# A change to a kernel

A Trainium2 kernel in raw Bass. Each change is traced through the code before it is run; then its result is given, and at the end why.

## The inputs

From the reference program:

~~~python
D_MODEL = 2048
BATCH = 1
SEQ = 256
DEPTH = 2
CHUNK = 64
EPS = 1e-6
D_MIX = D_MODEL
D_LRU = D_MIX // 2
LRU_BLOCKS = 16
LRU_BLOCK = D_LRU // LRU_BLOCKS
CONV_WIDTH = 4
LRU_C = 8.0
HEAD_DIM = 64
N_Q_HEADS = (D_MIX - D_LRU) // HEAD_DIM
N_KV_HEADS = 2
Q_PER_KV = N_Q_HEADS // N_KV_HEADS
Q_DIM = N_Q_HEADS * HEAD_DIM
KV_DIM = N_KV_HEADS * HEAD_DIM
IN_COLS = 2 * D_LRU + Q_DIM + 2 * KV_DIM
WINDOW = 128
WINDOW_CHUNKS = WINDOW // CHUNK
S5_GROUP = 16
S5_GROUPS = D_MODEL // S5_GROUP
S5_STATE = 64
D_FF = 4 * D_MODEL
N_EVEN = (DEPTH + 1) // 2
N_ODD = DEPTH // 2
NEG_INF = -1e30
kernel_name = "hybrid_rglru_swa_sink_s5_trunk"
~~~

The reference program's inputs, by name, type and shape:

~~~text
x: float32 [1, 256, 2048]
mix_norm_e: float32 [1, 2048]
w_in_e: float32 [1, 2048, 3328]
conv_w: float32 [1, 4, 1024]
conv_b: float32 [1, 1024]
lru_wa: float32 [1, 16, 64, 64]
lru_ba: float32 [1, 1024]
lru_wx: float32 [1, 16, 64, 64]
lru_bx: float32 [1, 1024]
lru_lambda: float32 [1, 1024]
q_gain: float32 [1, 64]
k_gain: float32 [1, 64]
sinks: float32 [1, 16]
w_out_e: float32 [1, 2048, 2048]
mix_norm_o: float32 [1, 2048]
s5_lam_re: float32 [1, 128, 64]
s5_lam_im: float32 [1, 128, 64]
s5_log_step: float32 [1, 128]
s5_b_re: float32 [1, 128, 64, 16]
s5_b_im: float32 [1, 128, 64, 16]
s5_c_re: float32 [1, 128, 16, 64]
s5_c_im: float32 [1, 128, 16, 64]
s5_d: float32 [1, 2048]
w_glu: float32 [1, 2048, 4096]
ffn_norm: float32 [2, 2048]
w_up: float32 [2, 2048, 8192]
w_down: float32 [2, 8192, 2048]
~~~

## The kernel

This version passes the check below. Parts that the changes do not touch are left out, as marked.

~~~python
from contextlib import ExitStack, contextmanager
import math
import concourse.bass as bass
from concourse import mybir
F32 = mybir.dt.float32
F32R = mybir.dt.float32r
ACT = mybir.ActivationFunctionType
ALU = mybir.AluOpType
AX = mybir.AxisListType
P = 128
D = 2048
L = 256
KC = D // P
EPS = 1e-6
DL = D // 2
LC = DL // P
NKV = 2
NH = 2 * LC + NKV
HD = 64
# ... lines 20 to 25 left out
UK = 4
NU = KC // UK
TW = 2 * P
# ... lines 29 to 44 left out
P_GT = P_XB + 4
P_OUT = P_GT + 4
# ... lines 47 to 51 left out
GATE0 = ATT0 + 2 * LC
G_MIX0, G_MIX1, G_FF0, G_FF1, C_D, C_CW, C_CB = 0, 16, 32, 48, 64, 80, 112
# ... lines 54 to 57 left out
class Tally:
    def __init__(self, sem, value=0):
        self.sem, self.start, self.count, self.seen = sem, value, 0, 0
# ... lines 61 to 66 left out
    def inc(self, ins):
        ins.then_inc(self.sem, 1)
        self.skip(1)
    def wait(self, eng, n=1):
        self.skip(n)
        eng.wait_ge(self.sem, self.value)
# ... lines 73 to 86 left out
def trunk_kernel(nc, x, mix_norm_e, w_in_e, conv_w, conv_b, lru_wa, lru_ba, lru_wx, lru_bx, lru_lambda,
                 q_gain, k_gain, sinks, w_out_e, mix_norm_o, s5_lam_re, s5_lam_im, s5_log_step,
                 s5_b_re, s5_b_im, s5_c_re, s5_c_im, s5_d, w_glu, ffn_norm, w_up, w_down, out):
    w_in, w_out, w_gl = w_in_e[0], w_out_e[0], w_glu[0]
    ctx = ExitStack()
    with ctx:
        def sb(name, shape, dt=F32, on=ctx):
            return on.enter_context(nc.sbuf_tensor(name, shape, dt))
        def sem(name):
            return ctx.enter_context(nc.semaphore(name))
# ... lines 97 to 103 left out
        with ExitStack() as o:
            xc = sb("xc", [P, LC, L], on=o)
            lr = sb("lr", [P, LC, L], on=o)
# ... lines 107 to 111 left out
        A2 = sb("A2", [P, KC, 2 * L], F32R)
        raw = sb("raw", [P, NU, UK, TW])
        Wh = sb("Wh", [P, NU, UK, TW], F32R)
        Wl = sb("Wl", [P, NU, UK, TW], F32R)
# ... lines 116 to 137 left out
        with ExitStack() as o:
            lt = sb("lt", [P, LC, L], on=o)
        qT = sb("qT", [P, LC, L])
        kvT = sb("kvT", [P, 2, L])
        with ExitStack() as o:
            li = sb("li", [P, LC, L], on=o)
        xb = sb("xb", [P, LC, L + 3])
        gT = sb("gT", [P, LC, L])
# ... lines 146 to 153 left out
        cross = sb("cross", [P, 2, 2, L])
# ... lines 155 to 176 left out
        ls = sb("ls", [P, 6, LC])
        am = sb("am", [P, 2, 6, NCH])
        ps = ctx.enter_context(nc.psum_tensor("ps", [P, 4, 512], F32))
        px = ctx.enter_context(nc.psum_tensor("px", [P, 4, 512], F32))
# ... lines 181 to 189 left out
        landed = [sem(f"landed{s}") for s in range(NU)]
# ... lines 191 to 202 left out
        lo_split = sem("lo_split")
        unit_done = sem("unit_done")
        crossed = sem("crossed")
        pair_read = sem("pair_read")
        hid_ready = sem("hid_ready")
        op_hi = sem("op_hi")
        a1_ready = sem("a1_ready")
        a2_ready = sem("a2_ready")
# ... lines 211 to 221 left out
        s5_exp = sem("s5_exp")
        s5_arg = sem("s5_arg")
        s5_small = sem("s5_small")
        lru_sp = sem("lru_sp")
        xb_ready = sem("xb_ready")
        g_ready = sem("g_ready")
# ... lines 228 to 233 stand in the diff
        lru_h = sem("lru_h")
        lru_y = sem("lru_y")
        qk_sq = sem("qk_sq")
        qk_sum = sem("qk_sum")
        qk_var = sem("qk_var")
        qk_root = sem("qk_root")
# ... lines 240 to 250 left out
        p_copied = sem("p_copied")
# ... lines 252 to 285 left out
        def steps_of(c):
            return slice(TPC * c, TPC * c + TPC)
        def win_bank():
            return px[:, 0, :]
        def ct_bank():
            return px[:, 2, 0:2 * HD].rearrange("p (k n) -> p k n", k=2)
        def k_bank():
            return px[:, 1, 0:HD].rearrange("p (t h) -> p t h", t=TPC)
        def v_bank():
            return px[:, 0, :].rearrange("p (t k n) -> p t k n", t=TPC, k=2)
        def y_bank():
            return px[:, 2, 0:L].rearrange("p (t n) -> p t n", t=TPC)
        def rho_bank():
            return px[:, 1, :].rearrange("p (t k n) -> p t k n", t=TPC, k=2)
        def g_bank():
            return px[:, 3, :].rearrange("p (t k n) -> p t k n", t=TPC, k=2)
        def glu_unit(u):
            s, h = divmod(u, 2)
            return s, (P_GLU + h) % 2
        def cos_of(c):
            return slot[:, c % NSLOT, S_COS:S_SIN].rearrange("p (t n) -> p t n", t=TPC).unsqueeze(2)\
                .to_broadcast([P, TPC, 2, NC4])
# ... lines 308 to 313 stand in the diff
            return px[:, half // 2, (half % 2) * L:(half % 2) * L + L]
        def out_before(j):
            return {6: range(5), 7: range(5, 6), 8: range(6, 8)}[j]
        def sum_bank(n):
            return px[:, 0 if n == 3 else 3, 0:L]
        def prepared_at(c):
# ... lines 320 to 322 left out
        def double_pairs(eng, n_pairs, body, *per_pair, first=0, last=0):
            for j in range(first):
                body(j, j % 2)
            mid = (n_pairs - first - last) // 2
            if mid:
                with trips(eng, mid, *per_pair) as i:
                    body(i * 2 + first, 0)
                    body(i * 2 + (first + 1), 1)
            for j in range(n_pairs - last, n_pairs):
                body(j, j % 2)
        @block.sync
        def _(sp):
            def load_pair(g, wide, row0, col0, turn=0):
                for s in range(NU):
                    if not (isinstance(g, int) and g == 0):
                        sp.wait_ge(lo_split, (g - 1) * NU + (s + 1))
                    src = wide[bass.ds(row0 + (s + turn) % NU * UK * P, UK * P), bass.ds(col0, TW)]
                    sp.dma_start(raw[:, s], src.rearrange("(c p) n -> p c n", p=P)).then_inc(landed[s], 16)
            def load_mlp(g0, layer, quarters=QTR):
                with sp.Fori(0, quarters) as q:
                    with sp.Fori(0, 8) as j:
                        load_pair(q * 16 + j + g0, w_up[layer], 0, q * D + j * TW)
                    with sp.Fori(0, 8) as j:
                        load_pair(q * 16 + j + (g0 + 8), w_down[layer], q * D, j * TW)
            def load_x(b):
                sp.dma_start(xin[:, :, bass.ts(b, 512)], x[0].rearrange("(a p) d -> p a d", p=P)[:, :, bass.ts(b, 512)])\
                    .then_inc(x_loaded[b], 16)
            def load_first(u):
                s, h = divmod(u, 2)
                if u >= NU:
                    sp.wait_ge(lo_split, u - NU + 1)
                src = w_in[s * UK * P:(s + 1) * UK * P, QKV0 + h * TW:QKV0 + (h + 1) * TW]
                sp.dma_start(raw[:, u % NU], src.rearrange("(c p) n -> p c n", p=P)).then_inc(landed[u % NU], 16)
# ... lines 356 to 363 left out
            for u in range(NU, 2 * NU):
                load_first(u)
            load_pair(P_Q + 2, w_in, 0, 2 * TW + QKV0)
            sp.wait_ge(zeroed, 1)
            for k, w in enumerate((lru_wa, lru_wx)):
                for h in range(2):
                    half = slice(64 * h, 64 * h + 64)
                    sp.dma_start(wax[half, k, :, half],
                                  w[0].rearrange("(c h) i j -> h i c j", h=2)[h]).then_inc(wax_loaded, 16)
# ... lines 373 to 380 stand in the diff
                load_pair(j + g, w_up[0], 0, j * TW + (QTR - 1) * D)
            for j in range(2):
                load_pair(g + 8 + j, w_down[0], (QTR - 1) * D, j * TW)
            sp.wait_ge(unit_done, (g + 8) * NU)
            def load_slot(c):
                if c >= NSLOT:
                    sp.wait_ge(s5_y, c - NSLOT + 1)
                sp.dma_start(slot[:, c % NSLOT, :], par_d[c]).then_inc(slot_loaded[c % NSLOT], 16)
            sp.wait_ge(kd_stored, 16)
            for j in range(2, 8):
                load_pair(g + 8 + j, w_down[0], (QTR - 1) * D, j * TW)
                if j - 2 < NSLOT:
                    load_slot(j - 2)
            def load_glu(u):
                s, h = divmod(u, 2)
                sp.wait_ge(lo_split, P_GLU * NU + u - NU + 1)
                src = w_gl[s * UK * P:(s + 1) * UK * P, h * D:h * D + TW]
                sp.dma_start(raw[:, u % NU], src.rearrange("(c p) n -> p c n", p=P)).then_inc(landed[u % NU], 16)
            def load_third(s):
                sp.wait_ge(lo_split, (P_GLU + 1) * NU + s + 1)
                src = w_gl[s * UK * P:(s + 1) * UK * P, TW:2 * TW]
                sp.dma_start(raw[:, s], src.rearrange("(c p) n -> p c n", p=P)).then_inc(landed[s], 16)
            for u in range(2 * NU):
                load_glu(u)
            for c in range(KC):
                sp.wait_ge(s5_ge, c + 1)
                sp.dma_start(y_d[c].rearrange("(t q) (j n) -> (q j) t n", t=TPC, j=CT), yb[:, c % 2])\
# ... lines 408 to 410 left out
                sp.wait_ge(y_stored[c % 2], 16 * (c // 2 + 1))
                if c >= 3:
                    sp.wait_ge(a2_ready, 48 + c - 2)
                sp.dma_start(yt[:, c % 3, :], y_d[c]).then_inc(y_loaded[c % 3], 16)
                if c in (12, 14):
                    load_third((c - 12) // 2)
            for s in range(2, NU):
                load_third(s)
            load_pair(P_GLU + 3, w_gl, 0, TW + D)
            with sp.Fori(2, 8) as j:
                for h in range(2):
                    load_pair(j * 2 + (h + P_GLU), w_gl, 0, j * TW + h * D)
            load_mlp(P_MLP1, 1)
            with sp.Fori(0, KC // 2) as i:
                sp.wait_ge(out_c, i + 1)
# ... lines 426 to 428 left out
            sp.wait_ge(out_stored, 16 * (KC // 2))
        @block.tensor
        def _(pe):
            mm = nc.tensor.matmul
            pe.wait_ge(consts, 1)
            pe.wait_ge(gain_loaded, 16)
            nc.tensor.transpose(px[:, 3, 0:KC], prow[0:KC, :], ident[0:KC, 0:KC]).then_inc(gain_t, 1)
# ... lines 436 to 445 left out
            def first_unit(u):
                s, h = divmod(u, 2)
                pe.wait_ge(lo_split, u + 1)
                pe.wait_ge(a1_ready, 2 * (s + 1))
                for t in range(2):
                    for c in range(UK):
                        k = s * UK + c
                        cols = slice(t * P, t * P + P)
                        wide = lambda: mm(ps[:, 2 * h + t, :], Wh[:, u % NU, c, cols], A1[:, k, :],
                                          start=(k == 0), stop=(k == KC - 1))
                        half = lambda: mm(ps[:, 2 * h + t, 0:L], Wl[:, u % NU, c, cols], A1[:, k, 0:L],
# ... lines 457 to 463 left out
                last.then_inc(unit_done, 1)
            def pair(g, d, A, ready=None, base=0, per_unit=0, turn=0, beside=None):
                b = 2 * d
                if not (isinstance(g, int) and g < 2):
                    pe.wait_ge(pair_read, g - 1)
                for s in range(NU):
                    pe.wait_ge(lo_split, g * NU + (s + 1))
                    if ready is not None:
                        pe.wait_ge(ready, base + per_unit * (s + 1))
                    for t in range(2):
                        for c in range(UK):
                            n = s * UK + c
                            k = (n + turn * UK) % KC
                            cols = slice(t * P, t * P + P)
                            wide = lambda: mm(ps[:, b + t, :], Wh[:, s, c, cols], A[:, k, :],
                                              start=(n == 0), stop=(n == KC - 1))
                            half = lambda: mm(ps[:, b + t, 0:L], Wl[:, s, c, cols], A[:, k, 0:L],
                                              start=False, stop=False)
                            if n == KC - 1:
                                half()
                                last = wide()
                            else:
                                wide()
                                last = half()
                    last.then_inc(unit_done, 1)
                    if beside:
                        beside(s)
            def channel_sum(n):
                pe.wait_ge(squared, 8 * n)
                mm(sum_bank(n), ones[:, :], ss[:, 0], start=True, stop=False)
                mm(sum_bank(n), ones[:, :], ss[:, 1], start=False, stop=True).then_inc(rms_sum, 1)
# ... lines 495 to 552 left out
            def scores(i):
# ... lines 554 to 558 left out
                for n in range(NCH):
                    for h in range(2):
                        half = slice(64 * h, 64 * h + 64)
# ... lines 562 to 566 left out
            def transpose_probs(i):
                pe.wait_ge(probs, i + 1)
                if i >= 1:
                    pe.wait_ge(p_copied, i)
# ... lines 571 to 574 left out
            def weigh_values(i):
                pe.wait_ge(p_copied, i + 1)
                if i >= 1:
                    pe.wait_ge(a2_ready, i)
                for n in range(NCH):
                    for h in range(2):
                        nk = P if n else CH
                        last = mm(px[64 * h:64 * h + 64, 3, n * CH:n * CH + CH],
# ... lines 583 to 585 left out
            def gates(c):
# ... lines 587 to 590 left out
                if c >= 2:
                    pe.wait_ge(gates_sg, c - 1)
                for k in range(2):
                    last = mm(px[:, c % 2, k * L:k * L + L], wax[:, k, c, :], xc[:, c, :], start=True, stop=True)
                last.then_inc(gates_mm, 1)
            def beside(n):
# ... lines 597 to 611 left out
                if not odd and 0 <= i < LC:
                    scores(i)
                if not odd and 0 <= i - 2 < LC:
                    transpose_probs(i - 2)
                if odd and 0 <= i - 2 < LC:
                    weigh_values(i - 2)
                if 0 <= n - GATE0 < LC:
# ... lines 619 to 626 stand in the diff
                if c >= 1:
                    pe.wait_ge(ct_ready, c)
                for k in range(2):
                    for g in range(2):
                        last = mm(ct_bank()[64 * g:64 * g + 64, k, :], craw[:, k, c, :], identg[:, g], start=True, stop=True)
                last.then_inc(ct_mm, 1)
            def s5_b_rows(c):
# ... lines 634 to 636 left out
                for t in range(TPC):
                    for k in range(2):
                        for g in range(2):
                            own = slice(64 * g, 64 * g + 64)
                            n = (2 * t + k) * HD
                            last = mm(win_bank()[own, n:n + HD], bp[own, c % 2, k, t].rearrange("p h j -> p (h j)"),
                                      ident[own, own], start=True, stop=True)
                last.then_inc(win_mm, 1)
            def s5_kernels(c):
# ... lines 646 to 648 left out
                for t in range(TPC):
                    for k in range(2):
                        for g in range(2):
                            own = slice(64 * g, 64 * g + 64)
                            last = mm(k_bank()[own, t, :], bp[own, c % 2, k, t].rearrange("p h j -> p (h j)"),
# ... lines 654 to 662 left out
            def mlp(g0, a1_at, a1_unit, a2_at, norm, last_hook=None, hook=None):
                def up(j, d, q=0, quarter0=True):
                    pair(q * 16 + j + g0, (g0 + d) % 2, A1, a1_ready, a1_at, a1_unit)
# ... lines 666 to 721 left out
            def glu_piece(n):
                u, t = divmod(n, 2)
                s, d = glu_unit(u)
                if n == 0:
                    pe.wait_ge(pair_read, P_GLU)
                if t == 0:
                    pe.wait_ge(lo_split, P_GLU * NU + u + 1)
                    pe.wait_ge(a2_ready, 48 + UK * (s + 1))
                for c in range(UK):
                    k = s * UK + c
                    cols = slice(t * P, t * P + P)
                    wide = lambda: mm(ps[:, 2 * d + t, :], Wh[:, u % NU, c, cols], A2[:, k, :],
                                      start=(k == 0), stop=(k == KC - 1))
                    half = lambda: mm(ps[:, 2 * d + t, 0:L], Wl[:, u % NU, c, cols], A2[:, k, 0:L],
# ... lines 736 to 742 left out
                if t == 1:
                    last.then_inc(unit_done, 1)
# ... lines 745 to 754 left out
            for n in range(9, 4 * NU):
                glu_piece(n)
            phase(P_GLU + 2, 14, A2)
            def frames_major(i):
# ... lines 759 to 761 left out
                for a in range(2):
                    for c in range(2):
                        last = nc.tensor.transpose(px[:, i % 2, (2 * a + c) * P:(2 * a + c + 1) * P],
# ... lines 765 to 772 left out
        def _(act):
            fn = nc.scalar.activation
            act.dma_start(prow[0:KC, :], mix_norm_e[0].rearrange("(c p) -> c p", p=P)).then_inc(gain_loaded, 16)
            hi = Tally(op_hi)
            xf = Tally(x_final)
            hid = Tally(hid_ready)
            var = Tally(rms_var)
            root = Tally(rms_root)
            gate = Tally(gated)
            act.preload_act_table(ACT.Copy)
            def split(g, s):
                act.wait_ge(landed[s], (g + 1) * 16)
# ... lines 785 to 792 stand in the diff
                        split(g + 1, s)
                        if beside:
                            beside(s)
                if before:
                    before()
                act.wait_ge(unit_done, (g + 1) * NU)
                cross_terms(d)
            def rms():
                act.preload_act_table(ACT.Sqrt)
                var.wait(act)
                root.inc(fn(rs[:, :], nv[:, :], ACT.Sqrt))
            def operand_from_x(j, col):
                xf.wait(act)
                for c in range(2):
                    last = fn(A1[:, bass.ds(j * 2 + c, 1), 0:L], xT[:, bass.ds(j * 2 + c, 1), :], ACT.Copy,
                              scale=gain(j * 2 + (col + c)))
                hi.inc(last)
            act.wait_ge(gain_ready, 1)
            for i in range(KC // 2):
                act.wait_ge(xt_done, i + 1)
                src = px[:, i % 3, :].rearrange("p (c t) -> p c t", c=2)
                fn(xT[:, 2 * i:2 * i + 2, :], src, ACT.Copy).then_inc(x_copied, 1)
                for c in range(2):
                    last = fn(A1[:, 2 * i + c, 0:L], src[:, c], ACT.Copy, scale=gain(G_MIX0 + 2 * i + c))
                hi.inc(last)
                if i % 2 == 1:
                    for u in (i - 1, i):
                        split(u // NU, u % NU)
            for a in range(2):
                if a:
                    act.wait_ge(x_squares, a)
                fn(la.rearrange("p c t -> p (c t)"), xin[:, a, :], ACT.Square, accum_out=xsq[:, a:a + 1]).then_inc(x_squares, 1)
            split(2, 0)
            split(2, 1)
            act.wait_ge(unit_done, 2 * NU - 1)
            cross_terms(0)
            split(2, 2)
            act.wait_ge(unit_done, 2 * NU)
            cross_terms(1)
            split(2, 3)
            rms()
            act.wait_ge(par_ready, 1)
            fn(s5w[:, 0, :], scol[:, 0:NT], ACT.Exp).then_inc(s5_exp, 1)
            pair(2, 0)
            act.wait_ge(s5_arg, 2)
            fn(s5w[:, 7, :], s5w[:, 1, :], ACT.Exp)
            fn(s5w[:, 8, :], s5w[:, 6, :], ACT.Tanh, scale=0.5)
            fn(ls[:, 1, :], ls[:, 0, :], ACT.Exp, scale=-1.0)
            fn(s5w[:, 4, :], s5w[:, 4, :], ACT.Sin)
            fn(s5w[:, 5, :], s5w[:, 5, :], ACT.Sin).then_inc(s5_exp, 1)
            pair(3, 1)
            pair(4, 0)
            def softmax_exp(i):
# ... lines 846 to 849 left out
                for n in range(NCH):
                    nk = P if n else CH
                    fn(pb[:, d, n, 0:nk], px[:, d, n * P:n * P + nk], ACT.Exp, bias=am[:, d, 1, n:n + 1],
                       scale=HD ** -0.5, accum_out=am[:, d, 2, n:n + 1])
                fn(am[:, d, 3, :], am[:, d, 1, :], ACT.Exp, bias=scol[:, NT + i:NT + i + 1]).then_inc(expd, 1)
            def copy_probs(i):
                d = i % 2
                act.wait_ge(p_t, i + 1)
                fn(pt[0:64, d, 0, :], px[0:64, 2, 0:P], ACT.Copy)
                fn(pt[:, d, 1:NCH, :], px[:, 2, P:NCH * P].rearrange("p (n q) -> p n q", n=NCH - 1), ACT.Copy)\
                    .then_inc(p_copied, 1)
            def attended(i):
                if i == 0:
# ... lines 863 to 868 stand in the diff
                fn(li[:, c], px[:, c % 2, L:2 * L], ACT.Sigmoid, bias=pcol2[:, C_BX + c:C_BX + c + 1])\
                    .then_inc(gates_sg, 1)
            def beside(n):
                if n == SLOT_ROOT:
                    act.wait_ge(qk_var, 1)
                    fn(root18[:, :], nv[0:NH, :], ACT.Sqrt).then_inc(qk_root, 1)
# ... lines 875 to 877 left out
                    act.dma_start(kd[0:64, 1, :], kvT[64:P, 0, :]).then_inc(kd_loaded, 16)
                i, odd = divmod(n - ATT0, 2)
                if odd and 0 <= i < LC:
                    softmax_exp(i)
                if not odd and 0 <= i - 2 < LC:
                    copy_probs(i - 2)
# ... lines 884 to 913 stand in the diff
                    fn(xin.rearrange("p a (i d) -> p a i d", i=8)[:, :, i, :],
                       px[:, i % 2, :].rearrange("p (a d) -> p a d", a=2), ACT.Copy).then_inc(out_c, 1)
            def mlp(g0, final, hook=None, last_hook=None):
                def up(j, d, q=0, quarter0=True, beside=None):
                    pair(q * 16 + j + g0, (g0 + d) % 2, beside=beside,
                         before=rms if quarter0 and isinstance(j, int) and j == 0 else None)
                    hid.wait(act)
                    c = (g0 + d) % 2
                    hi.inc(fn(A2[:, bass.ds(j * 2, 2), 0:L], cross[:, c], ACT.Copy))
                def down(j, d, q=0, nxt=True, beside=None):
                    pair(q * 16 + j + (g0 + 8), (g0 + d) % 2, nxt=nxt, beside=beside)
# ... lines 925 to 930 left out
                else:
                    double_pairs(act, 8, up, (hi, 2), (hid, 2), first=2)
                    double_pairs(act, 8, down)
                    with trips(act, QTR - 2, (hi, 8), (hid, 8)) as q:
                        double_pairs(act, 8, lambda j, d: up(j, d, q + 1, False), (hi, 2), (hid, 2))
                        double_pairs(act, 8, lambda j, d: down(j, d, q + 1))
                double_pairs(act, 8, lambda j, d: up(j, d, QTR - 1, False), (hi, 2), (hid, 2))
                xf.skip(8 * (QTR - 1))
# ... lines 939 to 942 left out
                else:
# ... lines 944 to 947 left out
                    double_pairs(act, 8, last_down, last=2)
                    store_frames(8)
            def s5_c_columns(c):
# ... lines 951 to 954 left out
                fn(ct[:, c % 2, 0].rearrange("p t h -> p (t h)"), ct_bank()[:, 0], ACT.Copy)
                fn(ct[:, c % 2, 1].rearrange("p t h -> p (t h)"), ct_bank()[:, 1], ACT.Copy, scale=-1.0)\
                    .then_inc(ct_ready, 1)
            def s5_b_rows(c):
# ... lines 959 to 961 left out
                fn(stg[:, c % 2, S_IN:S_OUT], win_bank(), ACT.Copy).then_inc(win_ready, 1)
# ... lines 963 to 967 left out
            def scaled_input(j, s):
                if j >= 1 and s == 2:
                    i, b = j - 1, (j - 1) % 2
                    xf.wait(act)
# ... lines 972 to 975 left out
                    for k in range(2):
                        last = fn(uc[:, b, k], xT[:, 2 * i + k, :].rearrange("p (n j) -> p j n", j=CT), ACT.Copy,
                                  scale=gain(G_MIX1 + 2 * i + k))
# ... lines 979 to 991 left out
            def s5_gelu(c):
# ... lines 993 to 995 left out
                fn(yb[:, c % 2], y_bank(), ACT.Gelu_apprx_tanh).then_inc(s5_ge, 1)
            def s5_high(c):
                act.wait_ge(y_loaded[c % 3], 16 * (c // 3 + 1))
                fn(A2[:, c, 0:L], yt[:, c % 3, :], ACT.Copy).then_inc(s5_hi, 1)
# ... lines 1000 to 1015 left out
            def glu_gate(j, c):
                act.wait_ge(pair_read, j + (P_GLU + 1))
                gate.inc(fn(cross[:, c], cross[:, c], ACT.Sigmoid))
                xf.wait(act)
                for k in range(2):
                    last = fn(A1[:, bass.ds(j + (k - 1), 1), 0:L], xT[:, bass.ds(j + (k - 1), 1), :], ACT.Copy,
                              scale=gain(j + (G_FF1 + k - 1)))
# ... lines 1023 to 1030 left out
            act.wait_ge(unit_done, (P_GLU + 2) * NU - 1)
            cross_terms(P_GLU % 2)
            split(P_GLU + 2, 2)
            act.wait_ge(unit_done, (P_GLU + 2) * NU)
# ... lines 1035 to 1042 left out
        def _(dve):
            tt, ts, stt = nc.vector.tensor_tensor, nc.vector.tensor_scalar, nc.vector.scalar_tensor_tensor
            seq = Tally(dve_seq)
            hi = Tally(op_hi)
# ... lines 1047 to 1049 left out
            def link(ins):
                seq.inc(ins)
                seq.again(dve)
            def split(g, s):
                dve.wait_ge(hi_split, g * NU + (s + 1))
                tt(Wl[:, s], raw[:, s], Wh[:, s].bitcast(F32), ALU.subtract).then_inc(lo_split, 1)
            def parameters():
# ... lines 1057 to 1066 left out
                link(ts(ls[:, 1, :], pcol2[:, C_LAM:C_LAM + LC], -1.0, None, ALU.mult))
                tt(ls[:, 0, :], ls[:, 1, :], pcol2[:, C_LAM:C_LAM + LC], ALU.max).then_inc(s5_arg, 1)
            dve.wait_ge(gain_t, 1)
            nc.vector.tensor_copy(pcol[:, 0:KC], px[:, 3, 0:KC]).then_inc(gain_ready, 1)
            dve.wait_ge(gain_ready, 1)
            for i in range(KC // 2):
                hi.wait(dve)
                dve.wait_ge(x_copied, i + 1)
                src = px[:, i % 3, :].rearrange("p (c t) -> p c t", c=2)
                for c in range(2):
                    k = 2 * i + c
                    last = stt(A1[:, k, L:2 * L], src[:, c], gain(G_MIX0 + k), A1[:, k, 0:L].bitcast(F32),
                               ALU.mult, ALU.subtract)
                last.then_inc(a1_ready, 1)
                if i % 2 == 1:
                    for u in (i - 1, i):
                        split(u // NU, u % NU)
            def inv_root(v, r, w, done=None):
# ... lines 1085 to 1088 left out
                if done is None:
# ... lines 1090 to 1092 left out
            def rms():
                sums.wait(dve)
                ts(nv[:, :], sum_bank(sums.value), 1.0 / D, EPS, ALU.mult, ALU.add).then_inc(rms_var, 1)
                root.wait(dve)
                inv_root(nv[:, :], rs[:, :], nw[:, :])
            rs2 = rs[:, :].unsqueeze(1).to_broadcast([P, 2, L])
            def pair(g, d, nxt=True, before=None, beside=None, dest=None):
                if nxt:
                    for s in range(NU):
                        split(g + 1, s)
                        if beside:
                            beside(s)
# ... lines 1105 to 1114 stand in the diff
                link(tt(dest, cross[:, d], rs2, ALU.mult))
            def residual(j, d):
                xs = xT[:, bass.ds(j * 2, 2), :]
                tt(xs, xs, cross[:, d], ALU.add).then_inc(x_final, 1)
            def operand_from_x(j, col):
                hi.wait(dve)
                for c in range(2):
                    k = bass.ds(j + c, 1)
                    last = stt(A1[:, k, L:2 * L], xT[:, k, :], gain(j + (col + c)), A1[:, k, 0:L].bitcast(F32),
                               ALU.mult, ALU.subtract)
                last.then_inc(a1_ready, 1)
# ... lines 1126 to 1130 left out
            S = [ls[:, k, :] for k in range(6)]
            def s5_arguments(part):
                if part == 0:
# ... lines 1134 to 1138 left out
                    for out_, turn in ((s2, 0.0), (c2, 0.25)):
                        link(ts(tmp, hb, TWO_PI_INV, turn, ALU.mult, ALU.add))
# ... lines 1141 to 1145 left out
                        link(ts(out_, out_, 2.0 * math.pi * turn, None, ALU.add))
# ... lines 1147 to 1150 left out
            def softplus(part):
# ... lines 1152 to 1160 left out
                if part == 1:
# ... lines 1162 to 1165 left out
                    ts(S[5], S[4], -1.0, None, ALU.mult).then_inc(lru_sp, 1)
# ... lines 1167 to 1215 left out
            def head_squares(j):
                if j >= 2:
                    dve.wait_ge(qk_sum, j - 1)
                for c in range(2 if j < 4 else 1):
                    src = qT[:, 2 * j + c] if j < 4 else kvT[:, 0]
# ... lines 1221 to 1223 left out
            for half in range(2):
                ts(sq[:, half, 0:P], ident[:, :], xsq[:, half:half + 1], None, ALU.mult).then_inc(squared, 4)
# ... lines 1226 to 1258 left out
            def attended(i):
                hi.wait(dve)
                tt(A2[:, LC + i, L:2 * L], px[:, 3, 0:L], A2[:, LC + i, 0:L].bitcast(F32), ALU.subtract)\
                    .then_inc(a2_ready, 1)
            def normed(i, half):
                return stt(qT[:, i], qT[:, i], pcol2[:, C_QG:C_QG + 1], wide_root(half), ALU.mult, ALU.mult)
            def beside(n):
# ... lines 1266 to 1269 left out
                if n == SLOT_SUM:
                    dve.wait_ge(qk_sum, 5)
                    ts(nv[0:NH, :], px[0:NH, 3, L:2 * L], 1.0 / HD, EPS, ALU.mult, ALU.add).then_inc(qk_var, 1)
                    dve.wait_ge(v_t, 1)
                    nc.vector.tensor_copy(vw[:, :, :], px[:, 2, 0:3 * P].rearrange("p (w n) -> p w n", w=3))\
# ... lines 1275 to 1293 left out
                    dve.wait_ge(qk_wide, 2)
                    normed(LC - 1, 7).then_inc(q_normed, 1)
                i, odd = divmod(n - ATT0, 2)
                if not odd and 0 <= i < LC:
                    softmax_max(i)
                if odd and 0 <= i - 1 < LC:
# ... lines 1300 to 1309 stand in the diff
                        dve.wait_ge(lru_a, c + 4)
                        link(tt(la[:, h], lr[:, h], lr[:, h], ALU.mult))
                        stt(lt[:, h], la[:, h], 1.0, lt[:, h], ALU.add, ALU.mult).then_inc(lru_m2, 1)
            for g in range(P_XB, P_OUT):
                j = g - P_XB
# ... lines 1315 to 1339 stand in the diff
                    pair(q * 16 + j + g0, c, beside=beside,
                         before=rms if quarter0 and isinstance(j, int) and j == 0 else None)
                    link(tt(cross[:, c], cross[:, c], rs2, ALU.mult))
                    stt(cross[:, c], cross[:, c], 0.0, cross[:, c], ALU.max, ALU.mult).then_inc(hid_ready, 1)
                    hi.wait(dve)
                    k = bass.ds(j * 2, 2)
                    tt(A2[:, k, L:2 * L], cross[:, c], A2[:, k, 0:L].bitcast(F32), ALU.subtract).then_inc(a2_ready, 1)
                def down(j, d, q=0, nxt=True, beside=None):
                    c = (g0 + d) % 2
                    pair(q * 16 + j + (g0 + 8), c, nxt=nxt, beside=beside)
                    residual(j, c)
# ... lines 1351 to 1356 left out
                else:
                    double_pairs(dve, 8, up, (hi, 2), (seq, 2), first=2)
                    double_pairs(dve, 8, down)
                    with trips(dve, QTR - 2, (hi, 8), (seq, 8)) as q:
                        double_pairs(dve, 8, lambda j, d: up(j, d, q + 1, False), (hi, 2), (seq, 2))
                        double_pairs(dve, 8, lambda j, d: down(j, d, q + 1))
                double_pairs(dve, 8, lambda j, d: up(j, d, QTR - 1, False), (hi, 2), (seq, 2))
                double_pairs(dve, 8, lambda j, d: down(j, d, QTR - 1,
# ... lines 1365 to 1409 left out
            def glu_gate(j, c):
                gate.wait(dve)
                link(tt(cross[:, c], cross[:, c], cross[:, 1 - c], ALU.mult))
                xs = xT[:, bass.ds(j - 1, 2), :].rearrange("p c (n i) -> p c i n", i=CT)
                tt(xs, xs, cross[:, c].rearrange("p c (i n) -> p c i n", i=CT), ALU.add).then_inc(x_final, 1)
# ... lines 1415 to 1432 left out
        def _(pool):
            tt = nc.gpsimd.tensor_tensor
            seq = Tally(pool_seq)
            xf = Tally(x_final)
            def link(ins):
                seq.inc(ins)
                seq.again(pool)
# ... lines 1440 to 1447 left out
            def rows(col, src, n):
                pool.dma_start(prow[col:col + n, :], src.rearrange("(c p) -> c p", p=P)).then_inc(par_loaded, 16)
            def rows2(col, src, n):
                pool.dma_start(prow2[col:col + n, :], src.rearrange("(c p) -> c p", p=P)).then_inc(par_loaded, 16)
# ... lines 1452 to 1461 left out
            for col, src in ((C_QG, q_gain), (C_KG, k_gain)):
                for h in range(2):
                    pool.dma_start(prow2[col:col + 1, h * HD:h * HD + HD], src).then_inc(par_loaded, 16)
# ... lines 1465 to 1474 left out
            def add_squares(xs):
                sqd.again(pool)
                link(tt(sq[:, :, :], xs, xs, ALU.mult))
                sqd.inc(tt(ss[:, :, :], ss[:, :, :], sq[:, :, :], ALU.add))
# ... lines 1479 to 1482 left out
            for j in range(4):
                c = slice(2 * j, 2 * j + 2)
# ... lines 1485 to 1487 left out
                link(tt(xc[:, c], xb[:, c, 0:L], column(C_CW), ALU.mult))
                for k in range(1, 4):
                    link(tt(sq[:, :, :], xb[:, c, k:k + L], column(C_CW + k * LC), ALU.mult))
                    link(tt(xc[:, c], xc[:, c], sq[:, :, :], ALU.add))
                tt(xc[:, c], xc[:, c], column(C_CB), ALU.add).then_inc(conv_done, 1)
            def norm_squares(count, skip):
                pool.wait_ge(rms_sum, count - 1)
                xf.skip(skip)
                zero_squares()
# ... lines 1497 to 1502 stand in the diff
                pool.dma_start(braw[:, k], s5_b[0].rearrange("(j g) p h -> (g p) j h", g=2)).then_inc(bc_loaded, 16)
            for k, s5_c in enumerate((s5_c_re, s5_c_im)):
                pool.dma_start(craw[:, k], s5_c[0].rearrange("g h p -> (g h) p").rearrange("(c p) n -> p c n", p=P))\
                    .then_inc(bc_loaded, 16)
            pool.wait_ge(d_zero, 1)
            pool.dma_start(dcol[CT - 1::CT, :], s5_d[0].rearrange("(t q) -> q t", q=2 * SH), allow_slow_non_contiguous=True)\
# ... lines 1509 to 1511 left out
            def product(out_re, out_im, a, b):
# ... lines 1513 to 1517 left out
                link(tt(out_re, shape(0), shape(1), ALU.subtract))
# ... lines 1519 to 1550 left out
            def turns(c):
# ... lines 1552 to 1555 left out
                half = t4.rearrange("p w t h j -> p w (t h j)")
# ... lines 1557 to 1572 left out
            def c_powers(c):
# ... lines 1574 to 1582 left out
                tt(to[:, :, 1], t4[:, 2], t4[:, 3], ALU.subtract).then_inc(wout_ready, 1)
# ... lines 1584 to 1619 left out
            for i in range(KC // 2):
                xf.wait(pool)
# ... lines 1622 to 1631 left out
            def s5_turned(c):
# ... lines 1633 to 1635 left out
                tt(zb[:, c % 2], ab[:, c % 2, 0], ab[:, c % 2, 1, :, ::-1, :], ALU.subtract).then_inc(s5_z, 1)
            def s5_low(c):
                pool.wait_ge(s5_hi, c + 1)
                tt(A2[:, c, L:2 * L], yt[:, c % 3, :], A2[:, c, 0:L].bitcast(F32), ALU.subtract).then_inc(a2_ready, 1)
# ... lines 1640 to 1673 left out
~~~

## The check

Each version is built for the chip and then run in the instruction-level simulator with its race detector on. The run must end, and the outputs must be finite and agree with the reference within bounds. A version can fail by a data race, a semaphore race, a deadlock, NaN or inf, wrong values, a read of memory that it has not written, or a refusal by the build. The simulator fills memory that was never written with NaN and refuses most reads of bytes that still belong to an earlier tile.

## Change 1, to the kernel above

~~~diff
--- before.py
+++ after.py
@@ -228,6 +228,7 @@
         conv_done = sem("conv_done")
         gates_mm = sem("gates_mm")
         gates_sg = sem("gates_sg")
+        lru_u = sem("lru_u")
         lru_a = sem("lru_a")
         lru_m2 = sem("lru_m2")
         lru_m = sem("lru_m")
@@ -308,6 +309,11 @@
         def sin_of(c):
             return slot[:, c % NSLOT, S_SIN:S_ALL].rearrange("p (t k n) -> p t k n", t=TPC, k=2)
         root18 = pb[0:NH, 0].rearrange("p n q -> p (n q)")[:, 0:L]
+        def out_unit(u):
+            return (u // 2, 2 + u % 2) if u < 8 else (u % 4, (u - 8) // 4)
+        def out_banks(p):
+            b = 2 * ((P_OUT + p) % 2)
+            return ps[:, b:b + 2, :] if p < 2 else px[:, 2 * (p - 2):2 * (p - 2) + 2, :]
         def squares_of(j, c):
             return pt[:, j % 2].rearrange("p n q -> p (n q)")[:, c * L:c * L + L]
         def wide_root(half):
@@ -373,8 +379,13 @@
                 load_pair(P_Q + 3 + k, w_in, 0, (3 + k) * TW + QKV0)
             with sp.Fori(0, 8) as j:
                 load_pair(j + P_XB, w_in, 0, j * TW)
-            for j in range(8):
-                load_pair(P_OUT + j, w_out, 0, j * TW, turn=2)
+            for u in range(4 * NU):
+                p, s = out_unit(u)
+                sp.wait_ge(lo_split, P_OUT * NU + u - NU + 1)
+                src = w_out[s * UK * P:(s + 1) * UK * P, p * TW:(p + 1) * TW]
+                sp.dma_start(raw[:, u % NU], src.rearrange("(c p) n -> p c n", p=P)).then_inc(landed[u % NU], 16)
+            for j in range(4, 8):
+                load_pair(P_OUT + j, w_out, 0, j * TW)
             load_mlp(P_MLP0, 0, QTR - 1)
             g = P_MLP0 + 16 * (QTR - 1)
             with sp.Fori(0, 8) as j:
@@ -619,8 +630,34 @@
                     gates(n - GATE0)
             for g in range(P_XB, P_OUT):
                 pair(g, g % 2, A1, beside=lambda s: beside((g - P_XB) * NU + s))
-            pair(P_OUT, P_OUT % 2, A2, turn=2, ready=a2_ready, base=0, per_unit=4)
-            double_pairs(pe, 7, lambda j, d: pair(j + (P_OUT + 1), (P_OUT + 1 + d) % 2, A2, turn=2), last=1)
+            for u in range(4 * NU):
+                p, s = out_unit(u)
+                if u == 0:
+                    pe.wait_ge(pair_read, P_OUT - 1)
+                if u == 2:
+                    pe.wait_ge(pair_read, P_OUT)
+                if u == 4:
+                    pe.wait_ge(gates_sg, LC)
+                if u == 6:
+                    pe.wait_ge(p_copied, LC)
+                pe.wait_ge(lo_split, P_OUT * NU + u + 1)
+                pe.wait_ge(a2_ready, {2: 4, 3: 8, 0: 12, 1: 16}[s])
+                for t in range(2):
+                    for c in range(UK):
+                        k = s * UK + c
+                        cols = slice(t * P, t * P + P)
+                        start, stop = (s, c) == (2, 0), (s, c) == (1, UK - 1)
+                        wide = lambda: mm(out_banks(p)[:, t, :], Wh[:, u % NU, c, cols], A2[:, k, :], start=start, stop=stop)
+                        half = lambda: mm(out_banks(p)[:, t, 0:L], Wl[:, u % NU, c, cols], A2[:, k, 0:L],
+                                          start=False, stop=False)
+                        if stop:
+                            half()
+                            last = wide()
+                        else:
+                            wide()
+                            last = half()
+                last.then_inc(unit_done, 1)
+            double_pairs(pe, 4, lambda j, d: pair(j + (P_OUT + 4), (P_OUT + d) % 2, A2))
             def s5_c_columns(c):
                 if c == 0:
                     pe.wait_ge(bc_loaded, 64)
@@ -785,8 +822,9 @@
                 if not (isinstance(g, int) and g == 0):
                     act.wait_ge(unit_done, (g - 1) * NU + (s + 1))
                 fn(Wh[:, s], raw[:, s], ACT.Copy).then_inc(hi_split, 1)
-            def cross_terms(d):
-                fn(cross[:, d], ps[:, 2 * d:2 * d + 2, L:2 * L], ACT.Copy).then_inc(crossed, 1)
+            def cross_terms(d, banks=None):
+                banks = ps[:, 2 * d:2 * d + 2, :] if banks is None else banks
+                fn(cross[:, d], banks[:, :, L:2 * L], ACT.Copy).then_inc(crossed, 1)
             def pair(g, d, nxt=True, before=None, beside=None):
                 if nxt:
                     for s in range(NU):
@@ -863,6 +901,9 @@
                     act.wait_ge(s5_small, 1)
                 act.wait_ge(att_o, i + 1)
                 hi.inc(fn(A2[:, LC + i, 0:L], px[:, 3, 0:L], ACT.Copy))
+            def gate_tanh(c):
+                act.wait_ge(gates_sg, c + 1)
+                fn(lt[:, c], lr[:, c], ACT.Tanh, scale=ls[:, 4, c:c + 1])
             def gates(c):
                 act.wait_ge(gates_mm, c + 1)
                 fn(lr[:, c], px[:, c % 2, 0:L], ACT.Sigmoid, bias=pcol2[:, C_BA + c:C_BA + c + 1])
@@ -884,30 +925,50 @@
                 if odd and 0 <= i - 2 < LC:
                     attended(i - 2)
                 if 0 <= n - GATE0 < LC:
+                    if n == GATE0:
+                        act.wait_ge(lru_sp, 1)
+                    else:
+                        gate_tanh(n - GATE0 - 1)
                     gates(n - GATE0)
                 if n == GATE0 + LC:
-                    act.wait_ge(gates_sg, LC)
-                    act.wait_ge(lru_sp, 1)
-                    for c in range(LC):
-                        fn(lt[:, c], lr[:, c], ACT.Tanh, scale=ls[:, 4, c:c + 1])
-                if n == GATE0 + LC + 1:
+                    gate_tanh(LC - 1)
                     for c in range(LC):
                         fn(lr[:, c], lr[:, c], ACT.Exp, scale=ls[:, 5, c:c + 1]).then_inc(lru_a, 1)
             for g in range(P_XB, P_OUT):
                 pair(g, g % 2, beside=lambda s: beside((g - P_XB) * NU + s))
-            for c in range(0, LC, 4):
-                act.wait_ge(lru_m2, c // 4 + 1)
-                fn(lt[:, c:c + 4], lt[:, c:c + 4], ACT.Sqrt).then_inc(lru_m, 1)
+            def out_split(u):
+                split(P_OUT + u // NU, u % NU)
+            def decay_root(h):
+                act.wait_ge(lru_m2, h + 1)
+                fn(lt[:, 4 * h:4 * h + 4], lt[:, 4 * h:4 * h + 4], ACT.Sqrt).then_inc(lru_m, 1)
+            def lru_high(h):
+                for c in range(4 * h, 4 * h + 4):
+                    act.wait_ge(lru_y, c + 1)
+                    hi.inc(fn(A2[:, c, 0:L], gT[:, c], ACT.Copy))
+            out_split(4)
+            decay_root(0)
+            out_split(5)
+            decay_root(1)
+            out_split(6)
             act.wait_ge(g_ready, 4)
             for c in range(0, LC, 4):
                 fn(gT[:, c:c + 4], gT[:, c:c + 4], ACT.Gelu_apprx_tanh).then_inc(lru_h, 1)
-            for c in range(LC):
-                act.wait_ge(lru_y, c + 1)
-                hi.inc(fn(A2[:, c, 0:L], gT[:, c], ACT.Copy))
+            out_split(7)
+            lru_high(0)
+            out_split(8)
+            out_split(9)
+            lru_high(1)
+            for u in range(10, 16):
+                out_split(u)
+            for p in range(4):
+                out_split(16 + p)
+                act.wait_ge(unit_done, P_OUT * NU + 13 + p)
+                cross_terms((P_OUT + p) % 2, out_banks(p))
+                operand_from_x(p, G_FF0)
             def out_pair(j, d):
-                pair(j + P_OUT, (P_OUT + d) % 2)
-                operand_from_x(j, G_FF0)
-            double_pairs(act, 8, out_pair, (hi, 2), (xf, 2))
+                pair(j + (P_OUT + 4), (P_OUT + d) % 2)
+                operand_from_x(j + 4, G_FF0)
+            double_pairs(act, 4, out_pair, (hi, 2), (xf, 2))
             def store_frames(j):
                 for i in out_before(j):
                     act.wait_ge(out_t, i + 1)
@@ -1105,10 +1166,10 @@
                 if before:
                     before()
                 evict(g, d, dest)
-            def evict(g, d, dest=None):
+            def evict(g, d, dest=None, banks=None):
                 dve.wait_ge(crossed, g + 1)
-                tt(cross[:, d] if dest is None else dest, ps[:, 2 * d:2 * d + 2, 0:L], cross[:, d], ALU.add)\
-                    .then_inc(pair_read, 1)
+                banks = ps[:, 2 * d:2 * d + 2, :] if banks is None else banks
+                tt(cross[:, d] if dest is None else dest, banks[:, :, 0:L], cross[:, d], ALU.add).then_inc(pair_read, 1)
                 dve.wait_ge(pair_read, g + 1)
             def projection(g, d, dest, **kw):
                 pair(g, d, **kw)
@@ -1300,10 +1361,6 @@
                     softmax_norm(i - 1)
                 if odd and 0 <= i - 2 < LC:
                     attended(i - 2)
-                if n == GATE0 + LC:
-                    dve.wait_ge(gates_sg, LC)
-                    for c in range(0, LC, 4):
-                        tt(li[:, c:c + 4], li[:, c:c + 4], xc[:, c:c + 4], ALU.mult)
                 if n == GATE0 + LC + 1:
                     for c in range(0, LC, 4):
                         h = slice(c, c + 4)
@@ -1315,25 +1372,53 @@
                 dest = xb[:, 2 * j:2 * j + 2, 3:3 + L] if j < 4 else gT[:, 2 * j - 8:2 * j - 6, :]
                 pair(g, g % 2, beside=lambda s: beside(j * NU + s))
                 tt(dest, cross[:, g % 2], rs2, ALU.mult).then_inc(xb_ready if j < 4 else g_ready, 1)
-            for c in range(0, LC, 4):
-                h = slice(c, c + 4)
-                dve.wait_ge(lru_m, c // 4 + 1)
-                link(tt(li[:, h], li[:, h], lt[:, h], ALU.mult))
-                for k in range(c, c + 4):
+            def out_split(u):
+                split(P_OUT + u // NU, u % NU)
+            def lru_input(h):
+                c = slice(4 * h, 4 * h + 4)
+                dve.wait_ge(lru_m, h + 1)
+                dve.wait_ge(lru_u, 4 * h + 4)
+                link(tt(li[:, c], li[:, c], lt[:, c], ALU.mult))
+            def lru_scan(h):
+                for k in range(4 * h, 4 * h + 4):
                     last = nc.vector.tensor_tensor_scan(la[:, k], lr[:, k], li[:, k], 0.0, ALU.mult, ALU.add)
                 link(last)
-                dve.wait_ge(lru_h, c // 4 + 1)
-                for k in range(c, c + 4):
+            def lru_gated(h):
+                dve.wait_ge(lru_h, h + 1)
+                for k in range(4 * h, 4 * h + 4):
                     tt(gT[:, k], gT[:, k], la[:, k], ALU.mult).then_inc(lru_y, 1)
-            for c in range(LC):
-                hi.wait(dve)
-                tt(A2[:, c, L:2 * L], gT[:, c], A2[:, c, 0:L].bitcast(F32), ALU.subtract).then_inc(a2_ready, 1)
+            def lru_low(h):
+                for c in range(4 * h, 4 * h + 4):
+                    hi.wait(dve)
+                    tt(A2[:, c, L:2 * L], gT[:, c], A2[:, c, 0:L].bitcast(F32), ALU.subtract).then_inc(a2_ready, 1)
+            out_split(4)
+            out_split(5)
+            lru_input(0)
+            lru_scan(0)
+            out_split(6)
+            lru_gated(0)
+            lru_input(1)
+            out_split(7)
+            lru_low(0)
+            lru_scan(1)
+            out_split(8)
+            lru_gated(1)
+            out_split(9)
+            lru_low(1)
+            for u in range(10, 16):
+                out_split(u)
+            for p in range(4):
+                out_split(16 + p)
+                c = (P_OUT + p) % 2
+                evict(P_OUT + p, c, banks=out_banks(p))
+                residual(p, c)
+                operand_from_x(p * 2, G_FF0)
             def out_pair(j, d):
                 c = (P_OUT + d) % 2
-                pair(j + P_OUT, c)
-                residual(j, c)
-                operand_from_x(j * 2, G_FF0)
-            double_pairs(dve, 8, out_pair, (hi, 2))
+                pair(j + (P_OUT + 4), c)
+                residual(j + 4, c)
+                operand_from_x(j * 2 + 8, G_FF0)
+            double_pairs(dve, 4, out_pair, (hi, 2))
             def mlp(g0, final, hook=None):
                 def up(j, d, q=0, quarter0=True, beside=None):
                     c = (g0 + d) % 2
@@ -1497,6 +1582,9 @@
                 with trips(pool, KC // 2, (xf, 1), (seq, 1), (sqd, 1)) as i:
                     xf.wait(pool)
                     add_squares(xT[:, bass.ds(i * 2, 2), :])
+            for c in range(LC):
+                pool.wait_ge(gates_sg, c + 1)
+                tt(li[:, c], li[:, c], xc[:, c], ALU.mult).then_inc(lru_u, 1)
             pool.wait_ge(a2_ready, KC)
             nc.gpsimd.memset(dcol[:, :], 0.0).then_inc(d_zero, 1)
             for k, s5_b in enumerate((s5_b_re, s5_b_im)):
~~~

### Trace

1. Hunks in order.
- `lru_u`: a new semaphore.
- `out_unit`, `out_banks`: unit order and PSUM banks for output pairs 0..3.
- SP: 16 single unit loads of `w_out`, then `load_pair` for pairs 4..7 without `turn`.
- PE: 16 units over `ps` and `px`, then four ordinary pairs.
- ACT: `cross_terms` takes banks; `gate_tanh` is spread over the gate slots; Exp comes one slot earlier; splits are interleaved with LRU work; four partial pairs precede a loop of four.
- DVE: `evict` takes banks; the li*xc product is removed; LRU work is interleaved with splits.
- Pool: li*xc per chunk, incrementing `lru_u`.

2. Unit order. NU = 4 and UK = 4. `out_unit` gives u=0 (0,2), 1 (0,3), 2 (1,2), ..., 7 (3,3), 8 (0,0), 9 (1,0), ..., 11 (3,0), 12 (0,1), ..., 15 (3,1). Each p gets s = 2, 3, 0, 1 once. SP loads rows `s*UK*P` and columns `p*TW`, and PE multiplies by `A2[:, s*UK+c]`. Weights and operand rows agree.

3. Loads and splits. 3328 input columns make 13 pairs, so P_OUT = 13 if numbering starts at 0 (the constants' lines are left out). SP for u waits `lo_split` >= 52+u-3, the split of the unit last held in raw slot u%4: u=0 waits 49, u=15 waits 64. ACT `split(13+u//4, u%4)` waits `landed` >= (g+1)*16 and `unit_done` >= (g-1)*4+s+1; for u=4 that is 53, PE's unit 0. Units 0..3 are split by pair 12's `nxt`. `out_split(16+p)` is pair 17, loaded by `load_pair(P_OUT + 4)`. No unit is missed or doubled, and PE's 16 increments end at 68 = 17*4.

4. PSUM accumulation. p=0 uses `ps` banks 2,3, p=1 banks 0,1, p=2 `px` 0,1 and p=3 `px` 2,3. Does any start clear another open group? `start` is true only at (s,c) == (2,0), once per t, and t selects its own bank. The eight open groups sit in eight banks. The half matmul follows a wide start, so its bits are set. The last instruction is the wide one with stop.

5. Who still holds those banks?
- `ps` 2,3 was pair 11's; `pair_read` >= 12 at u=0. `ps` 0,1 was pair 12's; `pair_read` >= 13 at u=2.
- `px` 0,1 held scores, then gates. ACT's last Sigmoid read increments `gates_sg` to 8, awaited at u=4; score reads by ACT and DVE came before the gates that reused the banks.
- `px` 2 held transposed probabilities; `p_copied` >= 8 at u=6.
- `px` 3 held attention output. No wait stands at u=6, but u=1 waited `a2_ready` >= 8, and the eighth is DVE's subtraction reading `px[:, 3, 0:L]`, itself after ACT's copy through `hi`. This closes it.

6. Reuse afterwards. Pair 17 writes `ps` 2,3 after `pair_read` >= 16, and p=0's eviction made 14. `ct_bank` in `px` 2 is written after pair 20, which waited for 19, above p=3's 17. The FFN `sum_bank` needs squares of all x, which follow every residual.

7. A2 readiness. Attention gives counts 1..8 for k = 8..15, LRU gives 9..16 for k = 0..7 in order. Thresholds {2:4, 3:8, 0:12, 1:16} match.

8. Can the new interleave deadlock?
- ACT: split 4 (unit 0), root 0 (`lru_m2` 1, from DVE's beside), split 5 (unit 1), root 1, split 6 (unit 2), gelu, split 7, high 0, split 8 (unit 4), split 9, high 1.
- DVE: 4, 5, input 0 (`lru_m` 1, `lru_u` 4), scan 0, 6, gated 0 (`lru_h` 1, after ACT's split 6), input 1 (`lru_m` 2), 7, low 0 (high 0 needs `lru_y` 4, already issued), scan 1, 8, gated 1, 9, low 1.
- High 1 needs `lru_y` 8 from gated 1, before DVE's split 9. Units 4 to 7 need only attention operands. Split 12 needs unit 8, which needs `a2_ready` 12, given by low 0.
Every wait looks backwards, so this order runs.

9. `act.wait_ge(lru_sp, 1)` moves from GATE0+LC up to GATE0. Is softplus produced by then? If DVE made it after that slot, ACT would stall the splits that DVE needs. The call site is left out. The printed beside lines from ATT0 on hold no softplus; nothing printed shows a fault.

10. Early tanh into `lt`. `lt` is allocated, freed, and `qT` follows with the same shape, so they share bytes. `gate_tanh(0)` runs at GATE0+1 = ATT0+17. PE's last qT reads are `scores(7)` at slot ATT0+14, and ACT's `softmax_exp(7)` at ATT0+15 reads that result from `px`, with a bias from DVE's maximum. ACT is in-order, so tanh follows. The exact waits of `softmax_exp` are left out, but they must cover the scores it reads. Tanh also waits `gates_sg` c+1 for its own `lr` write; the Exp of `lr` comes after all eight tanh, with `gates_sg` at 8.

11. Pool product. `li[:, c]` is written by the Sigmoid that increments `gates_sg`, and Pool waits c+1. xc came from Pool's own conv; the gate matmul that consumed it precedes the Sigmoid. All operands are SBUF, legal for GpSimd, and each partition stays on one core. The loop stands outside `norm_squares`, before `a2_ready` KC. DVE reads li after `lru_u` 4h+4. Later loads over xc's bytes follow Pool's wait for 16, which implies low 1 and thus `lru_u` 8.

12. DVE hazards without the old waits. Scan reads li after `link` and lr after `lru_a` in beside. Scan overwrites la after `lru_m`, which implies m2 finished reading. `lru_gated` reads la after `link(last)`. `lru_low` reads gT after `hi`, itself after `lru_y`. Closed.

13. Cross buffers. `cross_terms` for p=0 writes cross[1], last read by pair 11's product; ACT has waited `g_ready` 4. p=1 writes cross[0], covered by the same wait. p=2 writes cross[1] after `xf` for residual 0; the chain continues into the loop. ACT waits `unit_done` 65+p, exactly unit 12+p.

14. Operands and tallies. ACT's `operand_from_x(p)` doubles inside, and DVE passes `p*2`; in the loop j+4 against j*2+8. `residual` takes j+4. hi gets 8+4+4 after attention on both sides, xf 4+4. A1 is overwritten only after unit 12 of the output, past pair 12's A1 reads.

15. Forecast. Every printed counter and bank closes. The riskiest new access is p=3 writing `px` bank 3, closed by `pe.wait_ge(a2_ready, ...)` at u=1. The remaining doubt is the unseen position of softplus. The version is expected to pass.

Verdict before the run: it passes the check (chance of passing: 86 in 100).

### Result

The version failed with a data race.

~~~text
RaceCondition: Single-core race (core 0)
WRITE(A2) without proper synchronization with prior op READ(xc) which is Pool instruction #71, but this WRITE is only synchronized with Pool instructions through #70.
Prior Instruction I-15327 :  PL TensorTensor wait:S[gates_sg]>=5 out=[dt.float32@li_set+1024:[[2048, 128], [1, 256]]] in=[dt.float32@li_set+1024:[[2048, 128], [1, 256]], dt.float32@xc_set+1024:[[2048, 128], [1, 256]]] op=AluOpType.mult  update:S[lru_u]++1
Current Instruction I-10202 : ACT Activation wait:S[lru_y]>=3 out=[dt.float32r@A2_set+1024:[[8192, 128], [1, 256]]] in=[dt.float32@gT_set+512:[[2048, 128], [1, 256]], 0, 1, 0] func=ActivationFunctionType.Copy  update:S[op_hi]++1
~~~

## Trying a fix

The message sets ACT's copy into `A2` at offset 1024 (chunk 2, `lru_y` >= 3) against Pool instruction #71, the product reading `xc` at offset 1024 (chunk 4, `gates_sg` >= 5). `xc` is taken on `o`, before `A2`; they likely start on the same bytes. `A2` holds 512 values per chunk and `xc` 256, so `A2` chunks 0 to 3 cover all eight of `xc`. The change moved the product to Pool. DVE's `lru_input(0)` waits only `lru_u` >= 4, and `lru_gated(0)` precedes `lru_input(1)`, which waits 8. Thus `lru_y` 1 to 4 cover just four products, while `lru_high(0)` overwrites later ones' inputs. ACT needs all LC products before `lru_high` writes. A wait there leaves DVE's order intact; `lru_low(0)` already follows `lru_input(1)`.

~~~diff
--- before.py
+++ after.py
@@ -943,4 +943,5 @@
                 fn(lt[:, 4 * h:4 * h + 4], lt[:, 4 * h:4 * h + 4], ACT.Sqrt).then_inc(lru_m, 1)
             def lru_high(h):
+                act.wait_ge(lru_u, LC)
                 for c in range(4 * h, 4 * h + 4):
                     act.wait_ge(lru_y, c + 1)
~~~

With `lru_u` at 8, every Pool read of `xc` has finished before ACT's first LRU write into `A2`, chunk 3 of `A2` included. No cycle arises: the products wait only for `gates_sg`, complete before these splits, and DVE's `lru_input(1)` needs the same eight. No semaphore count changes and no space is added. The remaining risk is a second fault hidden in the output banks or the left-out lines. Chance of passing: 84 in 100.

The patched version passed the check.

The run confirms that ACT's wait on `lru_u` cures the reported race, on the simulator and not on a chip; the layout rested on left-out lines. ACT does not need all LC products before every write of `lru_high`, as the try said: with a common start, four products suffice for the first two high copies and seven for the fourth, so the wait orders slightly more than it must. The second call adds nothing. Placing `lru_input(1)` before `lru_gated(0)` on DVE is another place to mend, untested.

## Why change 1 failed

The deciding rule is in the Trainium skill's architecture overview: engines run in parallel and are ordered only through semaphores, so a partial count does not order what the counted engine issues later. Before the change, DVE made every product in its own program order before it raised `lru_y`. A chip could be harmed too: if Pool lags, it multiplies by overwritten values (not run).

The trace in hindsight. Step 11 went wrong. It closed the life of `xc` with "Later loads over xc's bytes follow Pool's wait for 16", assuming that only later loads reuse those bytes. It never asked which tensor lies there, although step 10 had made that very check for `lt` and `qT`.

The printed allocations show `xc` and `lr` on an `ExitStack`, with `A2` next in the printed lines. Laid over `xc` from a common start, the high halves that `lru_high(0)` writes fall on `xc` chunks 0, 2, 4 and 6, and the low halves of `lru_low(0)` on 1, 3, 5 and 7. The first therefore need seven products and the second all eight. Step 11 cited only `lru_u` 4h+4 for DVE's read of `li`, which proves four at `lru_input(0)`.

Step 12 reviewed the hazards without the old waits, but left out `A2` over `xc`. Step 15 consequently ranked the `px` bank 3 write as the riskiest access. Step 9's doubt about softplus was no fault: the patched version keeps that wait and passes.

To carry over. When a read moves to another engine, map the read buffer's bytes onto every tensor allocated over it, and check that each later write is ordered, directly or through other waits, after all the reads it overlaps.
